# A change to a kernel

A Trainium2 kernel in raw Bass. Each change is traced through the code before it is run; then its result is given, and at the end why.

## The inputs

From the reference program:

~~~python
D_MODEL = 1024
BATCH = 1
SEQ = 256
DEPTH = 2
N_MIXERS = 3
CHUNK = 128
Q_BLOCK = 128
NORM_EPS = 1e-6
MEM_TOKENS = 256
MEM_HEADS = 4
MEM_HEAD_DIM = 128
MEM_WIDTH = MEM_HEADS * MEM_HEAD_DIM
GM_GROUPS = 8
GM_GROUP_DIM = 128
GM_WIDTH = GM_GROUPS * GM_GROUP_DIM
MLA_HEADS = 8
MLA_NOPE = 128
MLA_ROPE = 64
MLA_V = 128
MLA_Q_LORA = 768
MLA_KV_LORA = 256
ROPE_THETA = 10000.0
ML_HEADS = 4
ML_DV = 256
ML_DK = 128
CONV_K = 4
FF_DENSE = 2816
N_EXPERTS = 8
TOP_K = 2
FF_EXPERT = 1792
kernel_name = 'hybrid_gmlp_mla_mlstm_memory_moe_trunk'
~~~

The reference program's inputs, by name, type and shape:

~~~text
x: float32 [1, 256, 1024]
mem: float32 [1, 256, 1024]
positions: int32 [1, 256]
attn_norm: float32 [2, 1024]
mem_norm: float32 [2, 1024]
w_mem_kv: float32 [2, 1024, 1024]
ffn_norm: float32 [2, 1024]
final_norm: float32 [1024]
gm_w_in: float32 [1, 1024, 2560]
gm_v_norm: float32 [1, 1024]
gm_w_s: float32 [1, 8, 128, 128]
gm_b_s: float32 [1, 8, 128]
gm_w_out: float32 [1, 1536, 1024]
mla_w_in: float32 [1, 1024, 1600]
mla_q_norm: float32 [1, 768]
mla_w_uq: float32 [1, 768, 1536]
mla_kv_norm: float32 [1, 256]
mla_w_ukv: float32 [1, 256, 2048]
mla_w_out: float32 [1, 1536, 1024]
ml_w_in: float32 [0, 1024, 3592]
ml_conv_w: float32 [0, 4, 1024]
ml_conv_b: float32 [0, 1024]
ml_gate_b: float32 [0, 8]
ml_h_norm: float32 [0, 1024]
ml_w_out: float32 [0, 1536, 1024]
ff_w_gate: float32 [1, 1024, 2816]
ff_w_up: float32 [1, 1024, 2816]
ff_w_down: float32 [1, 2816, 1024]
moe_w_router: float32 [1, 1024, 8]
moe_b_router: float32 [1, 8]
moe_w_gate: float32 [1, 8, 1024, 1792]
moe_w_up: float32 [1, 8, 1024, 1792]
moe_w_down: float32 [1, 8, 1792, 1024]
~~~

## The kernel

This version passes the check below. Parts that the changes do not touch are left out, as marked.

~~~python
import numpy as np
import concourse.bass as bass
from concourse import mybir
from contextlib import ExitStack
F32 = mybir.dt.float32
F32R = mybir.dt.float32r
I32 = mybir.dt.int32
ALU = mybir.AluOpType
ACT = mybir.ActivationFunctionType
AX = mybir.AxisListType
P = 128
D = 1024
SEQ = 256
NT = SEQ // P
KD = D // P
# ... lines 16 to 27 left out
E = 8
# ... lines 29 to 32 left out
EPS = 1e-6
MEM_SCALE = float(P) ** -0.5
MLA_SCALE = float(QK) ** -0.5
# ... lines 36 to 39 left out
BLOCKS = 2 * E + 2
# ... lines 41 to 47 left out
def two_pi_parts():
    parts, rest = [], TWO_PI
    for _ in range(3):
        m, e = np.frexp(rest)
        part = float(np.floor(m * 512) / 512 * 2.0 ** int(e))
        parts.append(part)
        rest -= part
    return parts + [float(np.float32(rest))]
def build(nc, x, mem, positions, attn_norm, mem_norm, w_mem_kv, ffn_norm, final_norm,
# ... lines 57 to 63 left out
    def add(w, k0, k, c0, n):
        units.append((rows(w, k0, k, c0, n), k, n))
        return len(units) - 1
    def add_wide(w, c0):
        return [add(w, 0, 4, c0, 512), add(w, 4, 4, c0, 512)]
    def add_kv(layer):
        w = w_mem_kv[layer]
        return [add(w, 0, KD, 0, 256), add(w, 0, KD, 256, 256)], add_wide(w, MEMW)
    def add_out(w):
        return [[add(w, k0, 4, c, 512) for c in (0, 512)] for k0 in OUT_ROWS]
    w = gm_w_in[0]
    U_Q0 = [add(w, 0, KD, 2 * GM + c, 256) for c in (0, 256)]
# ... lines 76 to 81 left out
    for h in range(2):
        gu = []
        for c, n in enumerate(F_CHUNKS[h]):
# ... lines 85 to 91 left out
        U_FF.append((gu, [add(ff_w_down[0], F_BLOCKS[0] * h + k0, k, c * 512, 512) for k0, k in DOWN_ROWS[h]
# ... lines 93 to 96 left out
    U_C = [add(w, 0, KD, c0, n) for c0, n in C_CHUNKS]
    U_Q1 = [add(w, 0, KD, QL + KVL + ROPE + c, 256) for c in (0, 256)]
# ... lines 99 to 103 left out
    U_UKV = [add(mla_w_ukv[0], 0, KVL // P, c * 1024, 1024) for c in range(2)]
    U_O1 = add_out(mla_w_out[0])
    U_OUT = (U_O0, U_O1)
    U_MOE = len(units)
# ... lines 108 to 145 left out
        before = 2 * u if u < U_FINE else 2 * U_FINE + FINE * (u - U_FINE)
# ... lines 147 to 187 left out
    T_MOE = T_OF["experts"]
# ... lines 189 to 191 left out
    slots = nc.dram_tensor("slots", (BLOCKS, P, D), F32, kind="Internal").ap()
    slot_rows = slots.rearrange("b p d -> (b p) d")
    XN_OF = numbered(("x0", 4), ("mem0", 2), ("fn0", 4), ("mem1", 2), ("x1", 4), ("fn1", 4), ("final", NT))
    N_MEM, N_X, N_FN, N_CQ, N_CKV, N_FINAL = (0, 3), (1, 4), (2, 7), 5, 6, 8
# ... lines 196 to 199 left out
    class Heads:
        def __init__(self, groups, s0, t0, last_out, cat0, values):
            self.groups, self.n, self.s0, self.t0 = groups, len(groups), s0, t0
            self.last_out, self.cat0, self.values = last_out, cat0, values
        def t_prob(self, g):
            return self.t0 + max(0, 2 * g - 1)
        def t_out(self, g):
            return self.t0 + 2 * g + 2 if g < self.n - 1 else self.last_out
    ctx = ExitStack()
    with ctx:
        def sb(name, shape, dt=F32):
            return ctx.enter_context(nc.sbuf_tensor(name, shape, dt))
        def sem(name):
            return ctx.enter_context(nc.semaphore(name))
# ... lines 214 to 222 left out
        h = sb("h", [P, NT, D])
        R1 = sb("R1", [P, 2048])
        R2 = sb("R2", [P, 2048])
        R3 = sb("R3", [P, 4096])
        GB1 = sb("GB1", [P, D])
        GB2 = sb("GB2", [P, D])
# ... lines 229 to 237 left out
        posi = sb("posi", [P, NT], I32)
# ... lines 239 to 242 left out
        rstd = sb("rstd", [P, 9, 2])
# ... lines 244 to 251 left out
        wr = sb("wr", [P, KD, E])
        br = sb("br", [P, E])
        lane = sb("lane", [P, E])
        gcol = sb("gcol", [P, KD])
        top = sb("top", [P, NT, 8])
        which = sb("which", [P, NT, 8], mybir.dt.uint32)
        half_sum = sb("half_sum", [P, NT, 2])
        ahead = sb("ahead", [P, NT, E])
        rt = sb("rt", [P, 12, NT, E])
# ... lines 261 to 266 stand in the diff
        gate_row = sb("gate_row", [P, 2, NT])
        rowf = sb("rowf", [P, 2, 2, NT])
        row_kept = sb("row_kept", [P, 2, NT], I32)
        row_to = sb("row_to", [P, 2, NT], I32)
        row_from = sb("row_from", [P, 2, NT], I32)
        A = [[ctx.enter_context(nc.psum_tensor(f"A{p}{t}", [P, 512], F32)) for t in range(2)]
             for p in range(2)]
# ... lines 274 to 295 left out
        rstd_done = sem("rstd_done")
        pool_step = sem("pool_step")
        xn_done = sem("xn_done")
# ... lines 299 to 309 left out
        tile_out, half_summed, rstd_0, gcol_in = (sem("tile_out"), sem("half_summed"), sem("rstd_0"),
                                                  sem("gcol_in"))
        router_set, ahead_set = sem("router_set"), sem("ahead_set")
        first_ahead = sem("first_ahead")
        rows_ready, xg_in, xrow_in = sem("rows_ready"), sem("xg_in"), sem("xrow_in")
        chunk_done = sem("chunk_done")
        y_stored, y_back = sem("y_stored"), sem("y_back")
# ... lines 317 to 323 stand in the diff
        block = ctx.enter_context(nc.Block())
        xTv = [a[:, :].rearrange("p (k s) -> p k s", s=SEQ) for a in xT]
        wkv = [a[:, 0:F_BLOCKS[0] * SEQ].rearrange("p (k s) -> p k s", s=SEQ) for a in wk]
        xg = [a[:, 0:KD * P] for a in xT]
        hT = [a[:, KD * P:KD * P + EB * P] for a in xT]
        ys = [wk[0][:, 0:D], wk[1][:, 3072 - D:3072]]
        xrow, yrow = R1[:, 0:D], R1[:, D:2 * D]
        xn = R1[:, :].rearrange("p (t d) -> p t d", t=NT)
        gu = xn
        lat = xn
        memt = R2[:, :].rearrange("p (t d) -> p t d", t=NT)
        gv = memt
        qn = R2[:, :].rearrange("p (h s) -> p h s", h=HEADS)
        xnT = R2[:, :].rearrange("p (k s) -> p k s", k=KD)
        fsilu = R2[:, 0:NT * 512].rearrange("p (t n) -> p t n", t=NT)
# ... lines 339 to 347 left out
        wsr = R3[:, 0:1024].rearrange("p (g s) -> p g s", g=NG)
        PP = R1[:, 0:1024].rearrange("p (a b) -> p a b", a=2)
        PPT = R1[:, 1024:2048].rearrange("p (a b) -> p a b", a=2)
        iota = cmask[:, :]
        sel_end = kr[:, 0].rearrange("p t s -> p (t s)")
        rows_n = R2[:, :].rearrange("p (t d) -> p t d", t=NT)
        y_from = [[R2[:, 0:D], R2[:, D:2 * D]], [R3[:, 2 * ECH:2 * ECH + D], GB1[:, :]]]
# ... lines 355 to 361 stand in the diff
        lat_heads = Heads(LAT_GROUPS, S_LAT, T_OF["lat"], T_OF["lat"] + 11, 0, lv)
        def raw_of(u, c0, c1):
            if slot(u) == RAW:
                return raw_wide[:, D + c0:D + c1]
            return raw[:, slot(u) * UNIT + c0:slot(u) * UNIT + c1]
        def raw_piece(u, i):
            return raw_of(u, bounds(u)[i], bounds(u)[i + 1])
# ... lines 369 to 379 left out
        def _(sp):
            def load(u, src):
                k, n = shape_of(u)
                if u >= RAW:
                    sp.wait_ge(lo_done, n_pieces(u + 1 - (WIDE if u >= U_WIDE else RAW)))
                if u == U_WIDE:
                    sp.wait_ge(used, U_Q1[1] + 1)
                dst = raw_of(u, 0, k * n)
                if u in (U_QR, *U_UQ):
                    dst = dst.rearrange("p (k h c) -> p k h c", k=k, h=src.shape[2])
                    for kk in range(k):
                        done = raw_full if kk == k - 1 else blocks_in
                        sp.dma_start(dst[:, kk], src[:, kk]).then_inc(done[slot(u)], 16)
                elif u in U_MIXED:
                    dst = dst.rearrange("p (k n) -> p k n", n=n)
                    sp.dma_start(dst[:, :, 0:256], src[0]).then_inc(mixed_in[U_MIXED.index(u)], 16)
                    sp.dma_start(dst[:, :, 256:512], src[1]).then_inc(raw_full[slot(u)], 16)
                else:
                    sp.dma_start(dst.rearrange("p (k n) -> p k n", n=n), src
                                 ).then_inc(raw_full[slot(u)], 16)
            sp.dma_start(GB2[0:1, :], attn_norm[0:1, :]).then_inc(gb2_first, 16)
            for half in range(2):
                cols = slice(half * 512, (half + 1) * 512)
                sp.dma_start(h[:, :, cols], x[0][:, cols].rearrange("(t p) d -> p t d", p=P)
                             ).then_inc(x_in[half], 16)
            for half in range(2):
                sp.dma_start(raw[:, half * 1024:(half + 1) * 1024].rearrange("p (k n) -> p k n", n=256),
# ... lines 407 to 409 left out
            sp.dma_start(memt, mem[0].rearrange("(t p) d -> p t d", p=P)).then_inc(mem_in, 16)
            sp.dma_start(GB1[:, :], mem_norm[0].partition_broadcast(P)).then_inc(gb1_first, 16)
            sp.dma_start(wsr, gm_w_s[0].rearrange("g t s -> t g s")).then_inc(ws_in, 16)
            clear_after = [u for gu, dn in U_FF for u in (*[v for chunk in gu for v in chunk], *dn)][:BLOCKS]
            for u in range(3, U_MOE):
                load(u, units[u][0])
                if u in clear_after:
                    b = clear_after.index(u)
                    sp.wait_ge(zero_set, 1)
                    sp.dma_start(slots[b].rearrange("p (a c) -> p a c", c=NT * P),
                                 sel[:, :].unsqueeze(1).to_broadcast([P, D // (NT * P), NT * P])
                                 ).then_inc(zero_in if b else y_stored, 16)
            def expert_loads(e, ve):
                for j in range(MU):
                    u = U_MOE + j
                    half = UNIT // 2
                    for i in range(2):
                        sp.wait_ge(lo_done, n_pieces(u - WIDE, ve) + pieces_under(j, half_ends(j)[i + 1]))
                        if j < GU_UNITS:
                            for g, k0, k, c0, n, b0, c_in in pieces_of(j, i):
                                src = (moe_w_gate, moe_w_up)[g][0, bass.ds(e, 1), k0 * P:(k0 + k) * P, c0:c0 + n]
                                dst = raw_of(u, b0 * 512, (b0 + k) * 512).rearrange("p (k n) -> p k n", n=512)
                                sp.dma_start(dst[:, :, c_in:c_in + n], src.rearrange("e (k p) n -> p (e k) n", p=P)
                                             ).then_inc(half_full[slot(u)][i], 16)
                        else:
# ... lines 435 to 437 left out
                            sp.dma_start(dst, src.rearrange("e (p k) n -> p (e k n)", p=P)[:, c0:c0 + half]
                                         ).then_inc(half_full[slot(u)][i], 16)
                    if j == 5:
                        for b in range(2):
                            sp.wait_ge(s_free[b], ve + S_MOE // 2 + 1)
                        sp.dma_start(slots[bass.ds(ve, 1)].rearrange("b p d -> p (b d)"), yrow
                                     ).then_inc(y_stored, 16)
                    if j == 9:
                        sp.wait_ge(xg_in, 16 * 2 * NT)
                        sp.wait_ge(t_done, ve * PER_T + T_MOE + 2)
                        sp.dma_start(xrow, slots[bass.ds(ve + 2, 1)].rearrange("b p d -> p (b d)")
                                     ).then_inc(xrow_in, 16)
            with sp.Fori(0, E) as e:
                expert_loads(e, e)
            sp.wait_ge(route_done, 1)
            rounds = sp.value_load(nround[0:1, 0:1], min_val=E, max_val=2 * E)
# ... lines 454 to 467 stand in the diff
            def a_job(j):
                if j >= 2:
                    pe.wait_ge(a_free[j % 2], 2 * (j // 2))
                return A[j % 2]
            def t_job(j):
                if j >= 2:
# ... lines 474 to 492 left out
            def project(u, pair, acts, k0=0, first=True, final=True, before=None):
                k, n = shape_of(u)
                for kk in range(k):
# ... lines 496 to 498 left out
                    for t in range(NT):
                        last = three(pair[t][:, 0:n], [a[:, k0 + kk, t * P:(t + 1) * P] for a in acts],
                                     (part(hi, u, kk, 0, n), part(lo, u, kk, 0, n)),
                                     first and kk == 0, final and kk == k - 1)
# ... lines 503 to 521 left out
            def transposes(j, blocks):
                bank = t_job(j)
                for i, b in enumerate(blocks):
# ... lines 525 to 529 left out
            def half_T(src, name, j0, half, parts=2):
                for t in range(NT):
                    pe.wait_ge(xn_done, XN_OF[name] + (2 * half + t + 1 if parts == 2 else t + 1))
                    transposes(j0 + 2 * half + t, [src[:, t, (4 * half + i) * P:(4 * half + i + 1) * P]
                                                   for i in range(4)])
            def attend(a, g, scores):
                if g + 1 < a.n:
                    t, hs, n = a.groups[g + 1]
                    bank = s_job(a.s0 + g + 1)
                    for i, hd in enumerate(hs):
# ... lines 540 to 544 left out
                if g >= 1:
# ... lines 546 to 549 left out
                    for i, hd in enumerate(hs):
# ... lines 551 to 580 left out
            for half in range(2):
                nc.tensor.matmul(A[1][half][:, :], ones[0:1, :], GB2[0:1, half * 512:(half + 1) * 512],
                                 start=True, stop=True).then_inc(gain_spread, 1)
            pe.wait_ge(consts, 1)
            def tile_T(half, t):
                pe.wait_ge(xn_done, XN_OF["x0"] + 2 * half + t + 1)
                transposes(T_X[0] + 2 * half + t, [xn[:, t, (4 * half + i) * P:(4 * half + i + 1) * P]
# ... lines 588 to 652 left out
            out_projection(0, (lambda: transposed(att.t_out(2), att.t_out(3)), lambda: gated_T(1),
                               lambda: transposed(T_U, T_U + 1), nothing,
                               lambda: transposed(T_U + 2, T_U + 3), nothing),
                           {0: {2: lambda: mix(1)}, 5: {2: lambda: half_T(xn, "fn0", T_FN[0], 0)}})
            def turn_fn(t):
                pe.wait_ge(xn_done, XN_OF["fn0"] + 2 + t + 1)
                transposes(T_FN[0] + 2 + t, [xn[:, t, (4 + i) * P:(5 + i) * P] for i in range(4)])
            def first_gate(us, pair):
# ... lines 661 to 665 left out
                for half, u in enumerate(us):
# ... lines 667 to 676 left out
            for hf in range(2):
# ... lines 678 to 686 left out
                for c, us in enumerate(gu_units):
# ... lines 688 to 703 left out
                for i in range(4):
                    second, c = divmod(i, 2)
# ... lines 706 to 722 left out
            half_T(xn, "x1", T_X[1], 0)
            project(U_V1[1], pair, xTv, 4, False, True)
            half_T(xn, "x1", T_X[1], 1)
# ... lines 726 to 803 left out
            def logits(t, *blocks):
                for kk in blocks:
# ... lines 806 to 812 left out
                    last = nc.tensor.matmul(logit_bank[t][:, 0:E], xnT[:, kk, t * P:(t + 1) * P], wr[:, kk, :],
# ... lines 814 to 839 left out
            pair, total = A[(A_RT + 1) % 2], A[A_RT % 2][0][:, E:2 * E]
            mask = rt[:, 0]
            def first_rows(t, blocks):
                for i in blocks:
                    b = i // 4
                    bank = t_job(T_MOE + b) if t == 0 and i % 4 == 0 else T[(T_MOE + b) % 2]
                    last = nc.tensor.matmul(bank[:, (i % 4) * P:(i % 4 + 1) * P], xn[:, t, i * P:(i + 1) * P],
# ... lines 847 to 857 left out
            nc.tensor.matmul(pair[0][:, 0:E], tris[:, :], mask[:, 0, :], start=True, stop=True
                             ).then_inc(first_ahead, 1)
            nc.tensor.matmul(pair[1][:, 0:E], ones[:, :], mask[:, 0, :], start=True, stop=False)
# ... lines 861 to 867 left out
            nc.tensor.matmul(pair[1][:, 0:E], tris[:, :], mask[:, 1, :], start=False, stop=True
# ... lines 869 to 876 left out
            rounds = pe.value_load(nround[0:1, 0:1], min_val=E, max_val=2 * E)
# ... lines 878 to 895 left out
            def rows_hi_first(ve):
                pe.wait_ge(t_free[T_MOE % 2], ve * PER_T + 2 * (T_MOE // 2) + 1)
                for kk in range(4):
                    split_ready(U_MOE, kk, ve)
                    for n, r in enumerate((lo, hi)):
# ... lines 901 to 906 left out
            def hidden_expert(ve, c, before=None):
# ... lines 908 to 911 left out
                for kk in range(4 if c == 0 else 0, KD):
                    if before and kk in before:
                        before[kk]()
                    j, i = divmod(KD * c + kk, 7)
# ... lines 916 to 923 left out
            def hidden_T_expert(ve, c, tj):
# ... lines 925 to 928 left out
                for n, nb_ in enumerate((4, 3)):
# ... lines 930 to 935 left out
            def down(ve, i):
# ... lines 937 to 945 left out
                for k, n in products:
                    at = k * D + n * 512 - second * UNIT
# ... lines 948 to 955 left out
            t1 = T_MOE + 2
            with pe.Fori(0, rounds) as ve:
# ... lines 958 to 964 left out
                hidden_T_expert(ve, 0, t1)
                for c in range(5, 7):
                    hidden_expert(ve, c)
                emptied_T(t1)
                emptied_T(t1 + 1)
                down(ve, 0)
                hidden_T_expert(ve, 1, t1 + 2)
                down(ve, 1)
                emptied_T(t1 + 2)
                emptied_T(t1 + 3)
                down(ve, 2)
                with pe.If(ve < rounds - 1):
                    turn_rows(t1 + 4, ve)
# ... lines 978 to 988 left out
        def _(act):
            def act_copy(out, in_):
                return nc.scalar.activation(out, in_, ACT.Copy)
            def split(u, it=0, ids=None):
                n = len(bounds(u)) - 1
                if u == 0 and ids[0] < 2:
                    act.wait_ge(unit0_in, 16)
                elif u < U_MOE:
                    act.wait_ge(raw_full[slot(u)], 16 * fills(u))
                if u in U_MIXED:
                    act.wait_ge(mixed_in[U_MIXED.index(u)], 16)
                if u in (U_QR, *U_UQ):
                    act.wait_ge(blocks_in[slot(u)], 16 * (QL // P - 1))
                if u >= SPLIT:
                    act.wait_ge(used, it * MU + u - SPLIT + 1)
                for i in range(n) if ids is None else ids:
                    if u >= U_MOE and i % (n // 2) == 0:
                        act.wait_ge(half_full[slot(u)][i // (n // 2)],
                                    half_landed((u - U_MOE) % MU, i // (n // 2), it))
                    act_copy(piece(hi, u, i), raw_piece(u, i)).then_inc(hi_done, 1)
            def square_sums(n, src, n_cols=D, c0=0, scratch=junk):
# ... lines 1010 to 1026 left out
            def attend(a, g, scale_of):
                if g + 1 < a.n:
# ... lines 1029 to 1033 left out
                    for i in range(len(hs)):
                        last = nc.scalar.activation(PP[:, (g + 1) % 2, i * n:(i + 1) * n],
                                                    S[gg % 2][:, i * n:(i + 1) * n], ACT.Exp,
                                                    bias=nb[:, gg, i:i + 1], scale=scale_of(t),
# ... lines 1038 to 1053 left out
            def scaled(n, t):
                return rstd[:, n, t:t + 1]
# ... lines 1056 to 1075 left out
            def gelu(u, j, dst, i):
                act.wait_ge(used, u + 1)
                for t in range(NT):
                    nc.scalar.activation(dst[:, t, i * 512:(i + 1) * 512], A[j % 2][t][:, :], ACT.Gelu,
                                         scale=scaled(N_X[0], t)).then_inc(a_free[j % 2], 1)
# ... lines 1081 to 1083 left out
            act.wait_ge(rstd_done, N_X[0] + 1)
# ... lines 1085 to 1137 left out
            act.wait_ge(rstd_done, N_FN[0] + 1)
            for hf in range(2):
# ... lines 1140 to 1144 left out
                for c, us in enumerate(gu_units):
# ... lines 1146 to 1154 left out
                    for t in range(NT):
                        done = a_free[j % 2] if len(us) == 4 else mixed_silu
                        nc.scalar.activation(fsilu[:, t, 0:n], A[j % 2][t][:, 0:n], ACT.Silu,
                                             scale=scaled(N_FN[0], t)).then_inc(done, 1)
# ... lines 1159 to 1187 left out
            act.wait_ge(rstd_done, N_X[1] + 1)
            for i, (c0, n) in enumerate(C_CHUNKS):
                j = A_C + i
                act.wait_ge(used, U_C[i] + 1)
                if c0 + n > D:
                    nc.scalar.activation(kraw[:, 0, :], A[j % 2][0][:, D - c0:n], ACT.Copy,
                                         scale=scaled(N_X[1], 0))
                    n = D - c0
                nc.scalar.activation(lat[:, 0, c0:c0 + n], A[j % 2][0][:, 0:n], ACT.Copy,
                                     scale=scaled(N_X[1], 0)).then_inc(a_free[j % 2], 1)
# ... lines 1198 to 1253 left out
            def half_square(t, half):
# ... lines 1255 to 1261 left out
                nc.scalar.activation(junk[:, half * 512:(half + 1) * 512], h[:, t, half * 512:(half + 1) * 512],
                                     ACT.Square, scale=D ** -0.5, accum_out=half_sum[:, t, half:half + 1]
# ... lines 1264 to 1276 left out
            for t in range(NT):
                if t:
                    act.wait_ge(rstd_done, N_FN[1] + 1)
                else:
                    act.wait_ge(rstd_0, 1)
                act.wait_ge(xn_done, XN_OF["fn1"] + 2 * t + 2)
                nc.scalar.activation(rows_n[:, t, :], xn[:, t, :], ACT.Copy, scale=scaled(N_FN[1], t)
# ... lines 1284 to 1295 left out
            def output_hi(c):
                if c:
                    act.wait_ge(used, rounds * MU + U_MOE)
                else:
                    act.wait_ge(y0_done, rounds)
# ... lines 1301 to 1310 left out
            def hidden_hi(c, tj, ve):
                for n, blocks in enumerate((4, 3)):
# ... lines 1313 to 1318 left out
            nc.scalar.activation(r1[:, 3, :], r1[:, 2, :], ACT.Exp).then_inc(rt_exp, 1)
# ... lines 1320 to 1322 left out
            rounds = act.value_load(nround[0:1, 0:1], min_val=E, max_val=2 * E)
            U, t1 = U_MOE, T_MOE + 2
            with act.Fori(0, rounds) as ve:
                output_rows(0, ve)
                output_rows(1, ve)
                split(U + 2, ve)
                silu(0, ve)
                split(U + 3, ve)
                split(U + 4, ve)
                silu(1, ve)
                split(U + 5, ve)
                split(U + 6, ve)
                silu(2, ve)
                hidden_hi(0, t1, ve)
                split(U + 7, ve)
                split(U + 8, ve)
                silu(3, ve)
                split(U + 9, ve)
                hidden_hi(1, t1 + 2, ve)
                split(U + 10, ve)
                split(U + 11, ve)
                with act.If(ve < rounds - 1):
                    gathered_hi(t1 + 4, ve)
                    split(U, ve + 1)
                    split(U + 1, ve + 1)
            act.wait_ge(sel_turned, 1)
            act_copy(selT[:, :], T[0][:, 0:NT * P]).then_inc(selT_set, 1)
# ... lines 1350 to 1356 stand in the diff
                    act.wait_ge(tile_summed, n)
                nc.scalar.activation(junk_end[:, cols], h[:, t, cols], ACT.Square, scale=D ** -0.5,
# ... lines 1359 to 1365 stand in the diff
            def step(ins):
                steps[0] += 1
                ins.then_inc(dve_step, 1)
                dve.wait_ge(dve_step, steps[0])
            def split(u, it=0, ids=None):
                for i in range(len(bounds(u)) - 1) if ids is None else ids:
                    dve.wait_ge(hi_done, n_pieces(u, it) + i + 1)
                    nc.vector.tensor_tensor(piece(lo, u, i), raw_piece(u, i),
                                            piece(hi, u, i).bitcast(F32), ALU.subtract
                                            ).then_inc(lo_done, 1)
            def normalise(n, src, dst, gain):
                dve.wait_ge(rstd_done, n + 1)
                for t in range(NT):
                    nc.vector.scalar_tensor_tensor(dst[:, t, :], src[:, t, :], rstd[:, n, t:t + 1],
                                                   gain[:, :], ALU.mult, ALU.mult).then_inc(xn_done, 1)
            def times_gain(half, gain):
                cols = slice(half * 512, (half + 1) * 512)
                times_row(half, gain[:, cols])
            def times_row(half, row):
                cols = slice(half * 512, (half + 1) * 512)
                for t in range(NT):
                    nc.vector.tensor_tensor(xn[:, t, cols], h[:, t, cols], row, ALU.mult
                                            ).then_inc(xn_done, 1)
            def memory_scale(layer):
                dve.wait_ge(rstd_done, N_X[layer] + 1)
                step(nc.vector.tensor_scalar(qscale[:, layer, :], rstd[:, N_X[layer], :], MEM_SCALE, None,
# ... lines 1392 to 1400 left out
            def maxima(a, g, scale_of, causal):
                if g + 1 < a.n:
# ... lines 1403 to 1406 left out
                    if causal:
                        own = bank[:, :, n - P:n]
                        step(nc.vector.tensor_tensor(own, own, cmask[:, :].unsqueeze(1).to_broadcast(
                            [P, len(hs), P]), ALU.add))
# ... lines 1411 to 1413 left out
            def values_lo(a, g):
                if g >= 1:
                    t, hs, _ = a.groups[g - 1]
                    blocks = slice(a.cat0 + hs[0], a.cat0 + hs[0] + len(hs))
# ... lines 1418 to 1442 left out
            def add_residual(j, c0, n, u):
                dve.wait_ge(used, u + 1)
                for t in range(NT):
                    nc.vector.tensor_tensor(h[:, t, c0:c0 + n], A[j % 2][t][:, 0:n], h[:, t, c0:c0 + n],
                                            ALU.add).then_inc(a_free[j % 2], 1)
            def added(j):
                dve.wait_ge(a_free[j % 2], 2 * (j // 2 + 1))
            def times_gain0(half, t):
                dve.wait_ge(gain_spread, half + 1)
                dve.wait_ge(x_in[half], 16)
                cols = slice(half * 512, (half + 1) * 512)
                nc.vector.tensor_tensor(xn[:, t, cols], h[:, t, cols], A[1][half][:, :], ALU.mult
                                        ).then_inc(xn_done, 1)
# ... lines 1456 to 1500 left out
            for t in range(NT):
                step(nc.vector.tensor_tensor(junk_v, gv[:, t, :], gv[:, t, :], ALU.mult))
                red = nc.vector.tensor_reduce(vss[:, t, :], junk_v.rearrange("p (g c) -> p g c", g=NG),
                                              AX.X, ALU.add)
# ... lines 1505 to 1521 left out
            def gate(jj):
# ... lines 1523 to 1525 left out
                for i in range(4):
# ... lines 1527 to 1529 left out
                    last = nc.vector.scalar_tensor_tensor(u_g, mixed.rearrange("p (t c) -> p t c", t=NT),
                                                          gbs[:, g:g + 1], u_g, ALU.add, ALU.mult)
# ... lines 1532 to 1549 left out
            times_gain(0, GB2)
# ... lines 1551 to 1555 left out
            def add_right(t):
                nc.vector.tensor_tensor(h[:, t, 512:D], A[j % 2][t][:, :], h[:, t, 512:D], ALU.add
                                        ).then_inc(a_free[j % 2], 1)
            def gain_right(t):
                dve.wait_ge(a_free[j % 2], 2 * (j // 2) + t + 1)
                nc.vector.tensor_tensor(xn[:, t, 512:D], h[:, t, 512:D], GB2[:, 512:D], ALU.mult
                                        ).then_inc(xn_done, 1)
# ... lines 1563 to 1572 left out
            dve.wait_ge(rstd_done, N_FN[0] + 1)
            def rotary_angles():
# ... lines 1575 to 1581 left out
                for i, quarter in enumerate((np.pi / 2, 0.0)):
                    step(nc.vector.tensor_scalar(turns, ang, float(quarter), float(1 / TWO_PI), ALU.add,
                                                 ALU.mult))
                    step(nc.vector.tensor_scalar(turns, turns, MAGIC, None, ALU.add))
                    step(nc.vector.tensor_scalar(turns, turns, -MAGIC, None, ALU.add))
                    csv = cs[:, i].rearrange("p t r -> p (t r)")
                    src = ang
                    for c in two_pi_parts():
                        step(nc.vector.scalar_tensor_tensor(csv, turns, -c, src, ALU.mult, ALU.add))
                        src = csv
                    step(nc.vector.tensor_scalar(csv, csv, float(quarter), 3.1415925, ALU.add, ALU.min))
# ... lines 1593 to 1596 left out
            for hf in range(2):
                gu_units, down_units = U_FF[hf]
                j0, tj = A_FF[hf], T_FH[hf]
                def hidden_lo(i, b0, n):
                    for t in range(NT):
                        hi_part, lo_part = [a[:, b0:b0 + n, t * P:(t + 1) * P] for a in wkv]
                        t_lo(tj + 2 * i + t, lo_part, hi_part, n)
                for c, us in enumerate(gu_units):
                    n = F_CHUNKS[hf][c]
                    split(us[0] + 2)
                    if c:
                        hidden_lo(c - 1, 4 * (c - 1), 4)
# ... lines 1609 to 1618 left out
                    for t in range(NT):
                        nc.vector.scalar_tensor_tensor(fhid[:, t, 512 * c:512 * c + n], A[j % 2][t][:, c0:c0 + n],
                                                       rstd[:, N_FN[0], t:t + 1], fsilu[:, t, 0:n],
                                                       ALU.mult, ALU.mult).then_inc(a_free[j % 2], 1)
                    split(us[-1] + 2)
                hidden_lo(2, 8, F_BLOCKS[hf] - 8)
# ... lines 1625 to 1641 left out
            times_gain(0, GB2)
            times_gain(1, GB2)
# ... lines 1644 to 1652 left out
            for i, (c0, n) in enumerate(C_CHUNKS):
                j = A_C + i
                dve.wait_ge(used, U_C[i] + 1)
                if c0 + n > D:
                    nc.vector.tensor_scalar(kraw[:, 1, :], A[j % 2][1][:, D - c0:n], rstd[:, N_X[1], 1:2],
                                            None, ALU.mult)
                    n = D - c0
                nc.vector.tensor_scalar(lat[:, 1, c0:c0 + n], A[j % 2][1][:, 0:n], rstd[:, N_X[1], 1:2], None,
# ... lines 1661 to 1663 left out
            for n, c0, c1 in ((N_CQ, 0, QL), (N_CKV, QL, D)):
                dve.wait_ge(rstd_done, n + 1)
                for t in range(NT):
                    last = nc.vector.scalar_tensor_tensor(lat[:, t, c0:c1], lat[:, t, c0:c1],
                                                          rstd[:, n, t:t + 1], GB1[:, c0:c1],
# ... lines 1669 to 1675 left out
            def rotate(src, dst, scratch, heads):
                c, s_ = [cs[:, i].unsqueeze(2).to_broadcast([P, NT, heads, 32]) for i in range(2)]
                x1, x2 = src[:, :, :, 0:32], src[:, :, :, 32:64]
                for i, (a, b) in enumerate(((x1, c), (x2, s_), (x2, c), (x1, s_))):
                    step(nc.vector.tensor_tensor(scratch[i], a, b, ALU.mult))
                step(nc.vector.tensor_tensor(dst[:, :, :, 0:32], scratch[0], scratch[1], ALU.subtract))
                return nc.vector.tensor_tensor(dst[:, :, :, 32:64], scratch[2], scratch[3], ALU.add)
# ... lines 1683 to 1734 left out
            def add_tile(t, c):
# ... lines 1736 to 1740 left out
                cols = slice(c * 512, (c + 1) * 512)
                nc.vector.tensor_tensor(h[:, t, cols], A[j % 2][t][:, :], h[:, t, cols], ALU.add
                                        ).then_inc(a_free[j % 2], 1)
            def gain_tile(t, c):
                j = A_OUT[1] + c
                dve.wait_ge(a_free[j % 2], 2 * (j // 2) + t + 1)
                cols = slice(c * 512, (c + 1) * 512)
                nc.vector.tensor_tensor(xn[:, t, cols], h[:, t, cols], GB1[:, cols], ALU.mult).then_inc(xn_done, 1)
            mask, lg, oh1, oh2 = (rt[:, i] for i in (0, 1, 3, 4))
            def choose(t):
                j = A_RT
                if t:
                    dve.wait_ge(rstd_done, N_FN[1] + 1)
# ... lines 1754 to 1756 left out
                nc.vector.scalar_tensor_tensor(lg[:, t, :], logit_bank[t][:, 0:E], rstd[:, N_FN[1], t:t + 1],
                                               br[:, :], ALU.mult, ALU.add).then_inc(a_free[j % 2], 1)
# ... lines 1759 to 1761 left out
                step(nc.vector.tensor_tensor(rt[:, 3:5, t, :], lane[:, :].unsqueeze(1).to_broadcast([P, 2, E]),
                                             which[:, t, 0:2].unsqueeze(2).to_broadcast([P, 2, E]), ALU.is_equal))
                nc.vector.tensor_tensor(mask[:, t, :], oh1[:, t, :], oh2[:, t, :], ALU.add).then_inc(mask_done, 1)
            def select(t):
                step(nc.vector.tensor_tensor(r1[:, 9, t:t + 1], mask[:, t, 0:1], rstd[:, N_FN[1], t:t + 1], ALU.mult))
# ... lines 1767 to 1770 left out
                nc.vector.tensor_scalar(sel[:, t * P:(t + 1) * P], iota, A[(A_RT + 1) % 2][t][:, 0:1],
                                        r1[:, 9, t:t + 1], ALU.is_equal, ALU.mult).then_inc(sel_done, 1)
# ... lines 1773 to 1790 left out
            select(1)
            j = A_RT + 1
            dve.wait_ge(route_mm, NT + 2)
            step(nc.vector.tensor_reduce(r1[:, 7, 0:1], A[A_RT % 2][0][:, E:2 * E], AX.X, ALU.max))
            step(nc.vector.tensor_scalar(r1[:, 7, 1:2], r1[:, 7, 0:1], P + 0.5, float(E), ALU.is_gt, ALU.mult))
            nc.vector.tensor_scalar(nround[:, :], r1[:, 7, 1:2], float(E), None, ALU.add).then_inc(route_done, 1)
            for t in range(NT):
                nc.vector.tensor_copy(ahead[:, t, :], A[j % 2][t][:, 0:E]).then_inc(a_free[j % 2], 1)
            dve.wait_ge(a_free[j % 2], 2 * (j // 2 + 1))
            nc.vector.tensor_tensor(r1[:, 2, :], top[:, :, 1], top[:, :, 0], ALU.subtract).then_inc(ahead_set, 1)
            def gathered_lo(tj, it, banks=(0, 1)):
                for b in banks:
                    j, cols = tj + b, slice(b * 512, (b + 1) * 512)
                    dve.wait_ge(t_free[j % 2], it * PER_T + 2 * (j // 2) + 1)
                    nc.vector.tensor_tensor(xg[1][:, cols], T[j % 2][:, :], xg[0][:, cols].bitcast(F32),
                                            ALU.subtract).then_inc(t_free[j % 2], 1)
            def output_lo(c):
                dve.wait_ge(y_hi, c + 1)
                cols = slice(c * 512, (c + 1) * 512)
                nc.vector.tensor_tensor(ys[1][:, cols], S[(S_MOE + c) % 2][:, :], ys[0][:, cols].bitcast(F32),
                                        ALU.subtract).then_inc(y_lo, 1)
            def add_rows(k, t):
                step(nc.vector.scalar_tensor_tensor(h[:, t, :], y_from[k][t], gate_row[:, k, t:t + 1],
                                                    h[:, t, :], ALU.mult, ALU.add))
            def add_output(t, c):
                dve.wait_ge(scat_done, 2 * c + t + 1)
                cols = slice(c * 512, (c + 1) * 512)
                nc.vector.scalar_tensor_tensor(h[:, t, cols], A[c][t][:, :], gate_last[:, t:t + 1],
                                               h[:, t, cols], ALU.mult, ALU.add).then_inc(rows_added, 1)
# ... lines 1820 to 1830 left out
            def hidden_lo(c, tj, ve):
                for n, blocks in enumerate((4, 3)):
                    j, at = tj + n, (7 * c + 4 * n) * P
                    dve.wait_ge(t_free[j % 2], ve * PER_T + 2 * (j // 2) + 1)
                    nc.vector.tensor_tensor(hT[1][:, at:at + blocks * P], T[j % 2][:, 0:blocks * P],
                                            hT[0][:, at:at + blocks * P].bitcast(F32), ALU.subtract
                                            ).then_inc(t_free[j % 2], 1)
            gathered_lo(T_MOE, 0, (0,))
            split(U_MOE, 0, (2,))
            gathered_lo(T_MOE, 0, (1,))
            split(U_MOE, 0, (3,))
            split(U_MOE + 1)
            dve.wait_ge(rt_exp, 1)
            step(nc.vector.tensor_scalar(r1[:, 4, :], r1[:, 3, :], 1.0, None, ALU.add))
            step(nc.vector.reciprocal(r1[:, 5, :], r1[:, 4, :]))
            step(nc.vector.tensor_tensor(r1[:, 6, :], r1[:, 3, :], r1[:, 5, :], ALU.mult))
            step(nc.vector.tensor_tensor(r1[:, 0, :], oh1[:, :, E - 1], r1[:, 5, :], ALU.mult))
            step(nc.vector.tensor_tensor(r1[:, 1, :], oh2[:, :, E - 1], r1[:, 6, :], ALU.mult))
# ... lines 1849 to 1857 stand in the diff
                split(U + 4, ve)
                split(U + 5, ve)
                multiply(1, ve)
                split(U + 6, ve)
                split(U + 7, ve)
                hidden_lo(0, t1, ve)
                multiply(2, ve)
# ... lines 1865 to 1899 stand in the diff
            def step(ins):
                steps[0] += 1
                ins.then_inc(pool_step, 1)
                pool.wait_ge(pool_step, steps[0])
            def gain(dst, vector, done, n=D):
                pool.dma_start(dst, vector.partition_broadcast(P)).then_inc(done, 16)
            def inverse_rms(out, sums, n_values, done, cols):
                step(nc.gpsimd.tensor_scalar(out, sums, 1.0 / n_values, EPS, ALU.mult, ALU.add))
                nc.gpsimd.tensor_tensor(out, out, mhalf[:, 0:cols], ALU.pow).then_inc(done, 1)
            def norm(n, n_values=D):
                pool.wait_ge(ssum_done, 2 * n + 2)
                inverse_rms(rstd[:, n, :], ssum[:, n, :], n_values, rstd_done, NT)
# ... lines 1912 to 1923 left out
            nc.gpsimd.iota(lane[:, :], pattern=[[1, E]], base=0, channel_multiplier=0,
# ... lines 1925 to 1928 left out
            pool.wait_ge(xn_done, XN_OF["mem0"])
            gain(GB2[:, :], ffn_norm[0], gb2_in)
# ... lines 1931 to 1939 left out
            pool.wait_ge(xn_done, XN_OF["fn0"])
# ... lines 1941 to 1947 left out
            pool.wait_ge(xn_done, XN_OF["mem1"])
            gain(GB2[:, :], attn_norm[1], gb2_in)
# ... lines 1950 to 1954 left out
            pool.wait_ge(xn_done, XN_OF["x1"])
            gain(GB1[:, 0:QL], mla_q_norm[0], gb1_in)
            gain(GB1[:, QL:D], mla_kv_norm[0], gb1_in)
# ... lines 1958 to 1963 left out
            nc.gpsimd.tensor_tensor(wr[:, :, :], wr[:, :, :], gcol[:, :].unsqueeze(2).to_broadcast([P, KD, E]),
                                    ALU.mult).then_inc(router_set, 1)
            pool.wait_ge(t_done, T_FN[1])
            gain(GB2[:, :], final_norm, gb2_in)
# ... lines 1968 to 1971 left out
            for t in range(NT):
                pool.wait_ge(half_summed, t + 1)
                pool.wait_ge(ssum_done, 2 * n + t + 1)
                step(nc.gpsimd.tensor_scalar(rstd[:, n, t:t + 1], half_sum[:, t, 0:1], half_sum[:, t, 1:2], EPS,
                                             ALU.add, ALU.add))
                nc.gpsimd.tensor_tensor(rstd[:, n, t:t + 1], rstd[:, n, t:t + 1], mhalf[:, 0:1], ALU.pow
                                        ).then_inc(rstd_done if t else rstd_0, 1)
# ... lines 1979 to 1981 left out
            step(nc.gpsimd.tensor_scalar(slot_of[:, :, :], ahead[:, :, :], 1e4, None, ALU.add))
            step(nc.gpsimd.tensor_tensor(slot_of[:, :, :], slot_of[:, :, :], mask, ALU.mult))
            step(nc.gpsimd.tensor_scalar(slot_of[:, :, :], slot_of[:, :, :], -1e4, None, ALU.add))
            step(nc.gpsimd.tensor_scalar(r1[:, 8, 0:1], r1[:, 7, 1:2], -float(P) / E, None, ALU.mult))
            step(nc.gpsimd.tensor_scalar(slot_last[:, :], slot_of[:, :, E - 1], r1[:, 8, 0:1], None, ALU.add))
# ... lines 1987 to 1992 left out
            step(nc.gpsimd.tensor_scalar(rowv, slot_of[:, :, :], P - 0.5, float(P * (E - 1)), ALU.is_gt, ALU.mult))
            step(nc.gpsimd.tensor_tensor(rowv, rowv, slot_of[:, :, :], ALU.add))
            step(nc.gpsimd.tensor_scalar(rt[:, 5, 0, :], lane[:, :], float(P), None, ALU.mult))
            step(nc.gpsimd.tensor_tensor(rowv, rowv, rt[:, 5, 0, :].unsqueeze(1).to_broadcast([P, NT, E]), ALU.add))
            step(nc.gpsimd.tensor_tensor(rowk, oh, rowv.unsqueeze(1).to_broadcast([P, 2, NT, E]), ALU.mult))
            for n in (4, 2):
                step(nc.gpsimd.tensor_tensor(rowk[:, :, :, 0:n], rowk[:, :, :, 0:n], rowk[:, :, :, n:2 * n], ALU.add))
            step(nc.gpsimd.tensor_tensor(rowf[:, 0], rowk[:, :, :, 0], rowk[:, :, :, 1], ALU.add))
            step(nc.gpsimd.tensor_scalar(row_to[:, :, :], rowf[:, 0], float(P), None, ALU.add))
            step(nc.gpsimd.tensor_scalar(r1[:, 8, 1:2], r1[:, 7, 1:2], float(P), float(P * (E - 1)), ALU.mult, ALU.add))
            step(nc.gpsimd.tensor_scalar(row_kept[:, :, :], rowf[:, 0], r1[:, 8, 1:2], None, ALU.is_lt))
            nc.gpsimd.tensor_scalar(rowf[:, 1], rowf[:, 0], r1[:, 8, 1:2], None, ALU.is_lt).then_inc(row_to_set, 1)
            pool.wait_ge(zero_in, 16 * (BLOCKS - 1))
            pool.wait_ge(y_stored, 16)
            pool.wait_ge(rows_ready, NT)
            pool.wait_ge(row_to_set, 1)
            for k in range(2):
# ... lines 2010 to 2022 stand in the diff
                                            bass.IndirectOffsetOnAxis(row_from[:, k, t:t + 1], 0)
# ... lines 2024 to 2032 stand in the diff
          "gm_w_in", "gm_v_norm", "gm_w_s", "gm_b_s", "gm_w_out",
          "mla_w_in", "mla_q_norm", "mla_w_uq", "mla_kv_norm", "mla_w_ukv", "mla_w_out",
          "ff_w_gate", "ff_w_up", "ff_w_down",
          "moe_w_router", "moe_b_router", "moe_w_gate", "moe_w_up", "moe_w_down"]
def kernel(**inputs):
    import concourse.bacc as bacc
# ... lines 2039 to 2045 left out
    out = nc.dram_tensor("out_0", (1, SEQ, D), F32, kind="ExternalOutput").ap()
# ... lines 2047 to 2049 left out
~~~

## The check

Each version is built for the chip and then run in the instruction-level simulator with its race detector on. The run must end, and the outputs must be finite and agree with the reference within bounds. A version can fail by a data race, a semaphore race, a deadlock, NaN or inf, wrong values, a read of memory that it has not written, or a refusal by the build. The simulator fills memory that was never written with NaN and refuses most reads of bytes that still belong to an earlier tile.

## Change 1, to the kernel above

~~~diff
--- before.py
+++ after.py
@@ -261,6 +261,7 @@
         r1 = sb("r1", [P, 10, NT])
         rsm = sb("rsm", [P, NT * 32])
         nround = sb("nround", [P, 1], I32)
+        nfinal = sb("nfinal", [P, 1], I32)
         slot_of = sb("slot_of", [P, NT, E])
         slot_last = sb("slot_last", [P, NT])
         gate_last = sb("gate_last", [P, NT])
@@ -317,7 +318,7 @@
         y_hi, y_lo, y0_done = sem("y_hi"), sem("y_lo"), sem("y0_done")
         gate_set, rows_added, tile_summed = sem("gate_set"), sem("rows_added"), sem("tile_summed")
         gates_set = sem("gates_set")
-        last_gained, last_out = sem("last_gained"), sem("last_out")
+        last_gained, mean_set, final_set = sem("last_gained"), sem("mean_set"), sem("final_set")
         act_step = sem("act_step")
         dve_step = sem("dve_step")
         out_done = sem("out_done")
@@ -355,7 +356,7 @@
         qr = GB1[:, :].rearrange("p (t h r) -> p t h r", t=NT, h=HEADS)
         qrT = GB2[:, :].rearrange("p (i s) -> p i s", i=4)
         tmp = R3[:, 3072:4096].rearrange("p (i t h r) -> p i t h r", i=4, t=NT, h=4)
-        gained, out_last = R2[:, 0:512], R2[:, 512:D]
+        gained, out_last = R2[:, 0:D], R2[:, D:D + 512]
         junk, junk_v, junk_end = R3[:, 3072:4096], R3[:, 2048:3072], R1[:, D:2 * D]
         mem_heads = [Heads(MEM_GROUPS, S_MEM[i], T_OF[f"att{i}"], last, KD, mv)
                      for i, last in enumerate((T_OF["att0"] + 7, T_OF["att1 last"]))]
@@ -454,14 +455,10 @@
             with sp.If(rounds > E):
                 with sp.Fori(0, E) as e:
                     expert_loads(e, e + E)
-            for n, (t, c) in enumerate(((0, 0), (0, 1), (1, 1), (1, 0))):
+            for t, c in ((0, 0), (0, 1), (1, 0)):
                 cols = slice(c * 512, (c + 1) * 512)
-                if n == 2:
-                    sp.wait_ge(last_out, 1)
-                else:
-                    sp.wait_ge(xn_done, XN_OF["final"] + 2 * t + c + 1)
-                sp.dma_start(out[0, t * P:(t + 1) * P, cols], out_last if n == 2 else xn[:, t, cols]
-                             ).then_inc(out_done, 16)
+                sp.wait_ge(xn_done, XN_OF["final"] + 2 * t + c + 1)
+                sp.dma_start(out[0, t * P:(t + 1) * P, cols], xn[:, t, cols]).then_inc(out_done, 16)
             sp.wait_ge(out_done, 16 * 2 * NT)
         @block.tensor
         def _(pe):
@@ -1350,7 +1347,7 @@
             output_hi(0)
             output_hi(1)
             for n in range(4):
-                t, c = divmod(n, 2)
+                c, t = divmod(n, 2)
                 cols = slice(c * 512, (c + 1) * 512)
                 act.wait_ge(rows_added, n + 1)
                 if n:
@@ -1359,7 +1356,9 @@
                                      accum_out=half_sum[:, t, c:c + 1]).then_inc(tile_summed, 1)
             act.wait_ge(last_gained, 1)
             act.wait_ge(rstd_done, N_FINAL + NT)
-            nc.scalar.activation(out_last, gained, ACT.Copy, scale=scaled(N_FINAL, 1)).then_inc(last_out, 1)
+            nc.scalar.activation(out_last, gained[:, 512:D], ACT.Copy, scale=scaled(N_FINAL, 1)).then_inc(act_step, 1)
+            act.wait_ge(act_step, 1)
+            act.dma_start(out[0, P:2 * P, 512:D], out_last).then_inc(out_done, 16)
         @block.vector
         def _(dve):
             steps = [0]
@@ -1849,9 +1848,11 @@
             nc.vector.tensor_tensor(gate_last[:, :], r1[:, 0, :], r1[:, 1, :], ALU.add).then_inc(gate_set, 1)
             dve.wait_ge(gate_set, 1)
             dve.wait_ge(route_done, 1)
+            dve.wait_ge(final_set, 1)
             rounds = dve.value_load(nround[0:1, 0:1], min_val=E, max_val=2 * E)
+            final = dve.value_load(nfinal[0:1, 0:1], min_val=E - 1, max_val=2 * E - 1)
             U, t1 = U_MOE, T_MOE + 2
-            with dve.Fori(0, rounds) as ve:
+            def first_units(ve):
                 split(U + 2, ve)
                 split(U + 3, ve)
                 multiply(0, ve)
@@ -1865,35 +1866,55 @@
                 split(U + 8, ve)
                 multiply(3, ve)
                 split(U + 9, ve)
+            with dve.Fori(0, final) as ve:
+                first_units(ve)
                 hidden_lo(1, t1 + 2, ve)
                 split(U + 10, ve)
                 split(U + 11, ve)
-                with dve.If(ve < rounds - 1):
-                    gathered_lo(t1 + 4, ve)
-                    split(U, ve + 1)
-                    split(U + 1, ve + 1)
+                gathered_lo(t1 + 4, ve)
+                split(U, ve + 1)
+                split(U + 1, ve + 1)
+            first_units(final)
             dve.wait_ge(gates_set, 1)
             dve.wait_ge(y_back, 16 * 2 * NT)
-            for k in range(2):
-                add_rows(k, 0)
+            add_rows(0, 0)
+            hidden_lo(1, t1 + 2, final)
+            add_rows(1, 0)
+            split(U + 10, final)
+            split(U + 11, final)
+            add_rows(0, 1)
+            add_rows(1, 1)
             output_lo(0)
-            add_rows(0, 1)
             output_lo(1)
-            add_output(0, 0)
-            add_output(0, 1)
-            add_rows(1, 1)
-            add_output(1, 0)
-            add_output(1, 1)
+            for c in range(2):
+                for t in range(NT):
+                    add_output(t, c)
             dve.wait_ge(gb2_in, 48)
+            def gained_last(c):
+                cols = slice(c * 512, (c + 1) * 512)
+                ins = nc.vector.tensor_tensor(gained[:, cols], h[:, 1, cols], GB2[:, cols], ALU.mult)
+                if c:
+                    ins.then_inc(last_gained, 1)
+                else:
+                    step(ins)
+            def mean(t):
+                dve.wait_ge(tile_summed, NT + t + 1)
+                nc.vector.tensor_scalar(rstd[:, N_FINAL, t:t + 1], half_sum[:, t, 0:1], half_sum[:, t, 1:2], EPS,
+                                        ALU.add, ALU.add).then_inc(mean_set, 1)
             dve.wait_ge(rows_added, 4)
-            nc.vector.tensor_tensor(gained, h[:, 1, 512:D], GB2[:, 512:D], ALU.mult).then_inc(last_gained, 1)
+            gained_last(1)
+            mean(0)
+            gained_last(0)
+            mean(1)
             dve.wait_ge(xrow_in, rounds * 16)
-            for t in range(NT):
-                dve.wait_ge(rstd_done, N_FINAL + t + 1)
-                for c in range(2 - t):
-                    cols = slice(c * 512, (c + 1) * 512)
-                    nc.vector.scalar_tensor_tensor(xn[:, t, cols], h[:, t, cols], rstd[:, N_FINAL, t:t + 1],
-                                                   GB2[:, cols], ALU.mult, ALU.mult).then_inc(xn_done, 1)
+            dve.wait_ge(rstd_done, N_FINAL + 1)
+            for c in range(2):
+                cols = slice(c * 512, (c + 1) * 512)
+                nc.vector.scalar_tensor_tensor(xn[:, 0, cols], h[:, 0, cols], rstd[:, N_FINAL, 0:1],
+                                               GB2[:, cols], ALU.mult, ALU.mult).then_inc(xn_done, 1)
+            dve.wait_ge(rstd_done, N_FINAL + 2)
+            nc.vector.tensor_scalar(xn[:, 1, 0:512], gained[:, 0:512], rstd[:, N_FINAL, 1:2], None, ALU.mult
+                                    ).then_inc(xn_done, 1)
         @block.gpsimd
         def _(pool):
             steps = [0]
@@ -2010,13 +2031,14 @@
                 for t in range(NT):
                     pool.indirect_dma_start(slot_rows, bass.IndirectOffsetOnAxis(row_to[:, k, t:t + 1], 0),
                                             rows_n[:, t, :], None).then_inc(xg_in, 16)
+            step(nc.gpsimd.tensor_tensor(row_from[:, :, :], row_to[:, :, :], row_kept[:, :, :], ALU.mult))
             pool.wait_ge(gate_set, 1)
-            nc.gpsimd.tensor_tensor(gate_row[:, :, :], rowf[:, 1], r1[:, 5:7, :], ALU.mult).then_inc(gates_set, 1)
             pool.wait_ge(route_done, 1)
             rounds = pool.value_load(nround[0:1, 0:1], min_val=E, max_val=2 * E)
             pool.wait_ge(xg_in, 16 * 2 * NT)
             pool.wait_ge(y_stored, rounds * 16 + 16)
-            step(nc.gpsimd.tensor_tensor(row_from[:, :, :], row_to[:, :, :], row_kept[:, :, :], ALU.mult))
+            nc.gpsimd.tensor_tensor(gate_row[:, :, :], rowf[:, 1], r1[:, 5:7, :], ALU.mult).then_inc(gates_set, 1)
+            pool.wait_ge(gates_set, 1)
             for k in range(2):
                 for t in range(NT):
                     pool.indirect_dma_start(y_from[k][t], None, slot_rows,
@@ -2024,9 +2046,7 @@
                                             ).then_inc(y_back, 16)
             n = N_FINAL
             for t in range(NT):
-                pool.wait_ge(tile_summed, 2 * t + 2)
-                step(nc.gpsimd.tensor_scalar(rstd[:, n, t:t + 1], half_sum[:, t, 0:1], half_sum[:, t, 1:2], EPS,
-                                             ALU.add, ALU.add))
+                pool.wait_ge(mean_set, t + 1)
                 nc.gpsimd.tensor_tensor(rstd[:, n, t:t + 1], rstd[:, n, t:t + 1], mhalf[:, 0:1], ALU.pow
                                         ).then_inc(rstd_done, 1)
 INPUTS = ["x", "mem", "positions", "attn_norm", "mem_norm", "w_mem_kv", "ffn_norm", "final_norm",
~~~

### Trace

1. Hunks in order.
- SBUF: adds `nfinal`, `[P, 1]` I32.
- Semaphores: drops `last_out`, adds `mean_set` and `final_set`.
- Views: `gained` becomes `R2[:, 0:D]`, `out_last` becomes `R2[:, D:D + 512]`.
- SP: three output stores gated by `xn_done`. The (1,1) store and the `last_out` wait go.
- ACT squares: `c, t = divmod(n, 2)`.
- ACT end: scales `gained[:, 512:D]`, increments `act_step`, issues its own store to `out_done`.
- DVE head: `dve.wait_ge(final_set, 1)`, then `final` loaded from `nfinal`; the loop body becomes `first_units`.
- DVE loop runs `final` trips without the `If`; the last trip is peeled and interleaved with `add_rows`. `mean` and `gained_last` are added, and the final scaling is rewritten.
- Pool: the `row_from` step moves up, `gate_row` moves down with a `gates_set` wait.
- Pool end: `tile_summed` wait and add replaced by `mean_set`.

2. Output counts. SP waits `xn_done` at final +1, +2 and, for (1,0), 2*1+0+1 = +3. DVE increments `xn_done` twice for tile 0 and once for tile 1: 3. `out_done` receives 3*16 from SP and 16 from ACT, 64 in total, and the wait is `16 * 2 * NT` = 64. The counts meet.

3. Square order. `add_output` now runs (t0,c0), (t1,c0), (t0,c1), (t1,c1). ACT with n = 0..3 gives c,t = (0,0), (0,1), (1,0), (1,1), the same order, each behind `rows_added` n+1. `mean(0)` waits `tile_summed` 3, when both halves of t=0 are summed; `mean(1)` waits 4. Correct.

4. Does `gained` overwrite a gather result still needed? `R2[:, 0:D]` is `y_from[0][0]` and `R2[:, D:D+512]` lies in `y_from[0][1]`. Their readers are `add_rows(0, 0)` and `add_rows(0, 1)`, both wrapped in `step`, whose `dve.wait_ge(dve_step, steps[0])` finishes each before `gained_last`. ACT writes `out_last` only after `last_gained`. `steps` counts straight-line Python calls, and the printed loop body holds no `step`. No overlap remains.

5. The tail of DVE. `gained_last(0)` is stepped, so the read in `tensor_scalar(xn[:, 1, 0:512], gained[:, 0:512], ...)` is ordered. `mean` to Pool passes by `mean_set`, Pool to DVE and ACT by `rstd_done`. ACT reads columns 512:D only, behind `last_gained`. ACT's self wait `act.wait_ge(act_step, 1)` orders its store only if no earlier line raises `act_step`; the printed lines show none, and the omitted ones cannot decide it.

6. Pool. `row_from` is formed from `row_to` and `row_kept`, both made by stepped operations, before it is used as an offset. The scatters only read `row_to`, so the moved read does not clash. `gate_row` reads `r1[:, 5:7, :]` after `gate_set`, and DVE reads `gate_row` after `gates_set`. Holding `gates_set` until `y_stored` reaches `rounds * 16 + 16` delays DVE only at its `dve.wait_ge(gates_set, 1)`, which now sits after `first_units(final)`.

7. Can that delay close a cycle with the last trip? The last `y_stored` is issued by SP at `j == 5`, after `lo_done` waits of the form `n_pieces(u - WIDE, ve) + ...` and `s_free` waits. `first_units(final)` supplies splits up to U+9 of the last trip before DVE waits for `y_back`. WIDE and `pieces_under` are left out, so the exact count cannot be formed; nothing printed shows a cycle. The question does not matter if DVE never gets there, which step 8 tests.

8. The new names. `dve.wait_ge(final_set, 1)` needs an increment. A search of the diff for `final_set` gives its declaration and this wait, no `.then_inc(final_set, ...)`. `nfinal` appears in its declaration and in `dve.value_load(nfinal[0:1, 0:1], ...)`, with no write. Could an unprinted line supply them? Unprinted lines are common to both versions, and the names are introduced by added lines. The hunk headers show no missing hunk: offsets run 0, +1, +1, -3, -3, -1, +1, +21, +22, each equal to the running sum of the line changes printed. So no line exists between them that adds a writer.

9. The natural place is the routing block on DVE. It reads `nc.vector.tensor_scalar(nround[:, :], r1[:, 7, 1:2], float(E), None, ALU.add).then_inc(route_done, 1)` and is followed directly by the `ahead` copies; it writes `nround` alone. Pool's stepped work on `r1[:, 7, 1:2]` writes `r1[:, 8, ...]`, not `nfinal`. Neither fills the gap.

10. Consequence by hand. DVE passes `gate_set` at 1 and `route_done` at 1. It then waits for `final_set`, which stays at 0. The value load behind it, which would read unwritten bytes of `nfinal`, is never reached. DVE performs no split of U+2 onward, so `lo_done` stops. SP's expert loads stop at their `lo_done` waits. PE stalls for lack of `lo` pieces and of `multiply` results. ACT stalls in its own loop as `used` and bank releases stop. Pool waits at `y_stored` for `rounds * 16 + 16`, at least 144. All five queues stand still.

11. Could another fault come earlier? The code ahead of the stall is unchanged apart from the Pool `row_from` move, closed in step 6, and the 4 bytes of `nfinal`. New operands are fp32 SBUF tensors on VectorE, ScalarE and Pool, and ACT's store is an ordinary copy. None gives the build a printed reason to refuse.

12. Weighing. The unmet `final_set` wait is certain on every schedule and comes before nearly all the new code. The unwritten `nfinal` read ranks behind it because the wait stands in front. The `act_step` and `y_back` questions lie further on. Forecast: a deadlock, with VectorE stuck at `dve.wait_ge(final_set, 1)`.

Verdict before the run: it deadlocks (chance of passing: 2 in 100).

### Result

The version deadlocked.

~~~text
DeadlockException: Deadlock detected!
simulate(): machine quiescent with 18 timeline(s) still parked — deadlock:
  The program has branches, so an instruction said to be still to come may never run.
  Core 0: DVE is stuck at I-6042 (TensorLoad, kernel.py:1852): final_set (Sem195) is 0 and must be >= 1. Nothing found on this core adds to it.
  Core 0: SP is stuck at I-6790 (FusedRegOps, just before kernel.py:433): lo_done (Sem121) is 158 and must be >= 160. DVE I-6069 (TensorTensor, kernel.py:1372) would add 1, but comes 9 instructions after I-6042, where DVE is stuck; 87 more instructions would add to it.
  Core 0: ACT is stuck at I-6844 (FusedRegOps, just before kernel.py:988): used (S
~~~

## Trying a fix

Steps 8 to 10 found it: DVE I-6042 is the parked wait, `final_set` 0 against 1; SP's `lo_done`, 158 against 160, follows from it. ACT's entry is cut. The routing block, where `r1[:, 7, 1:2]` is ready, must write `nfinal` and raise `final_set`.

~~~diff
--- before.py
+++ after.py
@@ -1794,4 +1794,5 @@
             step(nc.vector.tensor_scalar(r1[:, 7, 1:2], r1[:, 7, 0:1], P + 0.5, float(E), ALU.is_gt, ALU.mult))
             nc.vector.tensor_scalar(nround[:, :], r1[:, 7, 1:2], float(E), None, ALU.add).then_inc(route_done, 1)
+            nc.vector.tensor_scalar(nfinal[:, :], r1[:, 7, 1:2], float(E - 1), None, ALU.add).then_inc(final_set, 1)
             for t in range(NT):
                 nc.vector.tensor_copy(ahead[:, t, :], A[j % 2][t][:, 0:E]).then_inc(a_free[j % 2], 1)
~~~

`r1[:, 7, 1:2]` is 0 or 8 and stepped, so `nfinal` becomes 7 or 15, one below `nround` and within the load's limits, and `final_set` reaches 1 after that write. No buffer or semaphore is added. The remaining risk lies behind the old stall: the `act_step` wait for 1, should a left-out line raise it already, and the gather placed before the last `hidden_lo`. Both look likely to hold. Chance of passing: 88 in 100.

The patched version passed the check.

The run confirms that the write of `nfinal` together with the increment of `final_set` removes the deadlock, and that neither risk in the forecast, the `act_step` count or the `y_back` wait before the last `hidden_lo`, fails in the simulator; the patched version was not run on a chip. The patch cures the fault: it supplies a value and an increment, keeps every hunk of the change and gives up no overlap.

## Why change 1 failed

A wait needs an increment that reaches its count, and a load needs a write ordered before it. The rule comes from the code and the message. Before the change, VectorE waited only for `gate_set` and `route_done` here, both of which have an increment, and loaded only `nround`, whose write raises `route_done`.

The Trainium skill's page on debugging hangs lists unsatisfiable semaphore waits as a cause of hangs, so a chip would hang too (not run).

The trace in hindsight. Step 8 decided it. The message bears out the consequence in step 10 for VectorE, SP and ACT, and is cut off before it names TensorE or Pool. Three slips leave the finding intact. Step 8 gives the offsets as "0, +1, +1, -3, -3, -1, +1, +21, +22", nine values for ten hunks; the headers give 0, +1, +1, +1, -3, -3, -1, +1, +21, +22, still equal to the running sums. Step 11 says "unchanged apart from the Pool `row_from` move", but the `gate_row` operation also left that stretch. Step 11 also calls the new operands fp32, but `nfinal`, which the new value load reads, is I32. Steps 5 and 7 left doubts on omitted lines, `act_step` and the `y_back` cycle; the patched version keeps that code and passed, which settles both for the simulator only. The read of unwritten `nfinal`, which step 12 ranked second, would have shown next had only the increment been added; the patched version writes it.

To carry over. When a change adds a semaphore wait and a buffer read together, find the line that increments that semaphore and the line that writes that buffer, by name, before tracing the rest.
